# A change to a kernel

A Trainium2 kernel in raw Bass. Each change is traced through the code before it is run; then its result is given, and at the end why.

## The inputs

From the reference program:

~~~python
D_MODEL = 1024
BATCH = 1
SEQ = 512
DEPTH = 2
DEC_BATCH = 8
DEC_SEQ = 1
PAST_LEN = 4096
PAGE_SIZE = 128
R_HEADS = 4
R_DK = 128
R_DV = 128
G_HEADS = 4
G_EXP = 128
G_DV = 128
M_INNER = 2 * D_MODEL
M_HEADS = 4
M_DH = M_INNER // M_HEADS
M_CONV = 4
QKV_BLOCK = 4
D_FF = 2816
CHUNK = 64
EPS = 1e-6
ROPE_BASE = 10000.0
N_EVEN = (DEPTH + 1) // 2
N_ODD = DEPTH // 2
EVEN_IN = 2 * R_HEADS * (R_DK + R_DV) + 2 * G_HEADS * (G_EXP + G_DV)
EVEN_OUT = R_HEADS * R_DV + G_HEADS * G_DV
kernel_name = 'hybrid_retention_hgrn2_mlstm_macaron_step'
~~~

The reference program's inputs, by name, type and shape:

~~~text
x_prompt: float32 [1, 512, 1024]
x_sample: float32 [8, 1, 1024]
state_ret: float32 [8, 1, 4, 128, 128]
state_hgrn: float32 [8, 1, 4, 128, 128]
state_mlstm_C: float32 [8, 1, 4, 512, 512]
state_mlstm_n: float32 [8, 1, 4, 512]
state_mlstm_m: float32 [8, 1, 4]
state_mlstm_conv: float32 [8, 1, 3, 2048]
norm_g: float32 [2, 3, 1024]
final_norm_g: float32 [1024]
ffn_w_gate: float32 [2, 2, 1024, 2816]
ffn_w_up: float32 [2, 2, 1024, 2816]
ffn_w_down: float32 [2, 2, 2816, 1024]
ev_w_in: float32 [1, 1024, 4096]
ev_w_out: float32 [1, 1024, 1024]
ret_norm_g: float32 [1, 4, 128]
hg_norm_g: float32 [1, 4, 128]
hg_lb_logits: float32 [3, 512]
ml_w_in: float32 [1, 1024, 4096]
ml_conv_w: float32 [1, 4, 2048]
ml_conv_b: float32 [1, 2048]
ml_w_q: float32 [1, 512, 4, 4]
ml_w_k: float32 [1, 512, 4, 4]
ml_w_v: float32 [1, 512, 4, 4]
ml_w_ig: float32 [1, 6144, 4]
ml_b_ig: float32 [1, 4]
ml_w_fg: float32 [1, 6144, 4]
ml_b_fg: float32 [1, 4]
ml_norm_g: float32 [1, 4, 512]
ml_skip: float32 [1, 2048]
ml_w_down: float32 [1, 2048, 1024]
~~~

## The kernel

This version passes the check below. Parts that the changes do not touch are left out, as marked.

~~~python
import math
from contextlib import ExitStack
import numpy as np
import concourse.bass as bass
from concourse import mybir
F32 = mybir.dt.float32
F32R = mybir.dt.float32r
U32 = mybir.dt.uint32
ALU = mybir.AluOpType
ACT = mybir.ActivationFunctionType
AX = mybir.AxisListType
P = 128
DM = 1024
KD = DM // P
TP = 512
NS = 8
T = TP + NS
HT = T // 2
NC = TP // P
# ... lines 20 to 22 left out
NH = 4
MI = 2048
KM = MI // P
DH = MI // NH
PAST = 4096
EPS = 1e-6
# ... lines 29 to 32 left out
V_CW, V_CB, V_MG, V_SK = 0, 64, 80, 96
V2_ROWS = 112
C_ID, C_CAUS, C_BD, C_SEL, C_EYE = 0, 128, 256, 288, 800
C_PERS = C_EYE + NS * NS
# ... lines 37 to 42 left out
def shape_tables():
    pers = np.zeros((P, C_PERS), np.float32)
# ... lines 45 to 73 left out
def hybrid_trunk(nc, a, o):
    ctx = ExitStack()
    with ctx:
        sems = {}
        def S(name):
            if name not in sems:
                sems[name] = ctx.enter_context(nc.semaphore("s_" + name))
            return sems[name]
# ... lines 82 to 86 left out
        def place(name, shape, dt=F32, at=None):
            size = (int(np.prod(shape[1:])) * 4 + 31) // 32 * 32
            offset = cur[0] if at is None else at
            if at is None:
                cur[0] += size
            assert offset + size <= avail, (name, offset + size, avail)
            return nc.alloc_sbuf_tensor_at("m_" + name, list(shape), dt, offset=base + offset)
        x = place("x", [P, KD, T])
        pers = place("pers", [P, C_PERS])
        vec1 = place("vec1", [P, V1_ROWS])
        vec2 = place("vec2", [P, V2_ROWS])
        ones = place("ones", [P, P])
        lbv = place("lbv", [P, 8, NH])
        acc = place("acc", [P, T])
        rstd = place("rstd", [P, T])
        tmp = [place(f"tmp{i}", [P, T]) for i in range(4)]
# ... lines 103 to 144 left out
        xm = place("xm", [P, KM, T])
        xc = place("xc", [P, KM, T])
        zz = place("zz", [P, KM, T])
# ... lines 148 to 151 left out
        c_stage = place("c_stage", [NS * 3, MI], at=tail)
        gwr = place("gwr", [P, 2, 3, KM, 4, 4], at=h_end)
        gwp = place("gwp", [P, KM, 4, 4], at=h_end + 6144)
        assert h_end + 6144 + 1024 <= h_at + 3 * KM * T * 4
        y_hi = place("y_hi", [P, KM, T], F32R, at=h_at)
        y_lo = place("y_lo", [P, KM, T], F32R, at=h_at + KM * T * 4)
        n_row = place("n_row", [NH, 2, TP])
        n_tok = place("n_tok", [NS * NH, DH])
# ... lines 160 to 173 stand in the diff
        k_tok = place("k_tok", [P, NC, DH])
        m_vtok = place("m_vtok", [P, NC, DH])
        assert cur[0] <= n_end
        cur[0] = w_at
        CR = 8
# ... lines 179 to 193 stand in the diff
            return ps[:, 2 * i:2 * i + 2, 0:HT]
        def two(ap):
            return ap.rearrange("p (a b) -> p a b", a=2)
        ident = pers[:, C_ID:C_ID + P]
# ... lines 198 to 208 left out
        def _(sp):
            sp.dma_start(pers[:, :], a["c_pers"]).then_inc(S("ld_pers"), 16)
# ... lines 211 to 219 left out
            for r0, src, i in rows:
                sp.dma_start(v_stage[r0:r0 + src.shape[0], i, :], src).then_inc(S("ld_vec"), 16)
            for c in range(NC):
                sp.dma_start(x_tok[:, c, :], a["x_prompt"][0, c * P:(c + 1) * P, :]).then_inc(S("ld_x"), 16)
            sp.dma_start(x_tok[0:NS, NC, :], a["x_sample"][:, 0, :]).then_inc(S("ld_x"), 16)
            def load(u, slot, src, kt, first=False):
                if not first:
                    sp.wait_ge(S("w_lo"), u - 1)
# ... lines 228 to 251 left out
            sp.wait_ge(S("w_mm"), first_unit["out_e"])
            for r, name in enumerate(("state_ret", "state_hgrn")):
                if r:
                    sp.wait_ge(S("st_sent"), 16)
                sp.dma_start(st_in[:, :, :], a[name].rearrange("b n h k v -> k (b n h) v")).then_inc(S("ld_st"), 16)
            sp.wait_ge(S("st_sent"), 32)
# ... lines 258 to 261 left out
            sp.wait_ge(S("w_mm"), first_unit["out_o"])
            sp.wait_ge(S("conv_sent"), 16 * 3)
# ... lines 264 to 266 left out
            for n in range(NH * NS * 4 + CR):
                if n >= CR:
                    sp.wait_ge(S("c_new"), n - CR + 1)
                    sp.dma_start(o["C_s"][memory(n - CR)], c_ring[:, n % CR, :]).then_inc(S(f"c_slot{n % CR}"), 16)
                m = n - 2
                if n < CR:
                    m = n
                elif n < CR + 2 or m >= NH * NS * 4:
                    continue
                if m >= CR:
                    sp.wait_ge(S(f"c_slot{m % CR}"), 32 * (m // CR))
                    sp.wait_ge(S("c_q"), m - CR + 1)
# ... lines 279 to 286 stand in the diff
        def _(pool):
            nc.gpsimd.memset(ones[:, :], 1.0).then_inc(S("ones"), 1)
            pool.wait_ge(S("x_add"), 2 * KD)
            pool.dma_start(tab[:, :], a["c_even"]).then_inc(S("ld_tab"), 16)
            for h in range(2 * NH):
                pool.wait_ge(S("st_out"), h + 1)
                pool.dma_start(o[("ret_p", "hgrn_p")[h // NH]][0, 0, h % NH], st_out[:, h, :]).then_inc(S("st_p_sent"), 16)
            for r, name in enumerate(("ret_s", "hgrn_s")):
                pool.wait_ge(S("st_new"), NS * NH * (r + 1))
                pool.wait_ge(S("st_q"), r + 1)
                pool.dma_start(o[name].rearrange("b n h k v -> k (b n h) v"), st_in[:, :, :]).then_inc(S("st_sent"), 16)
# ... lines 298 to 312 left out
            pool.dma_start(o["conv_s"][:, 0, 0:2, :], a["state_mlstm_conv"][:, 0, 1:3, :]).then_inc(S("conv_sent"), 16)
            pool.wait_ge(S("conv_o"), 4)
            pool.dma_start(o["conv_p"][0, 0], conv_o[0:3, :]).then_inc(S("conv_sent"), 16)
            pool.dma_start(o["conv_s"][:, 0, 2, :], conv_o[3:11, :]).then_inc(S("conv_sent"), 16)
            with nc.allow_non_contiguous_dma(reason="a few numbers"):
# ... lines 318 to 327 stand in the diff
            for c in range(5):
                rows = P if c < NC else NS
# ... lines 330 to 336 stand in the diff
            done = [0]
            def link(ins):
                done[0] += 1
                ins.then_inc(S("act_own"), 1)
                act.wait_ge(S("act_own"), done[0])
            def hi(u, j, kt, first=False):
# ... lines 343 to 345 left out
                nc.scalar.activation(w_hi[:, j % 2, 0:kt * P], w_raw[:, j % 2, 0:kt * P], ACT.Copy).then_inc(S("w_hi"), 1)
            def norm(s, last=False):
                act.wait_ge(S("var"), s + 1)
                nc.scalar.activation(rstd[:, :], rstd[:, :], ACT.Sqrt).then_inc(S("std"), 1)
                for k in range(KD):
                    if not last:
                        act.wait_ge(S("xn_f"), KD * s + k + 1)
                        nc.scalar.activation(n_hi[:, k, :], tmp[k % 2][:, :], ACT.Copy).then_inc(S("xn_hi"), 1)
            def square(xs, d, dd):
                act.wait_ge(S("x_add"), KD * xs + d + 1)
                act.wait_ge(S("ones"), 1)
                nc.scalar.activation(tmp[2 + dd][:, :], x[:, bass.ds(d, 1), :].rearrange("p a t -> p (a t)"), ACT.Square)\
                    .then_inc(S("x_sq"), 1)
            def up(n):
                u0, f0 = first_unit[f"up{n}"], KF * n
                def body(i, last=False, first=False):
                    for c in range(2):
                        hi(u0 + 4 * i + 2 * c + 1, 2 * c + 1, KD, first and c == 0)
                        act.wait_ge(S("w_mm"), u0 + 4 * i + 2 * c + 1)
                        nc.scalar.activation(two(tmp[c][:, :]), pair(2 * c), ACT.Silu).then_inc(S("silu"), 1)
                        hi(u0 + 4 * i + 2 * c + 2, (2 * c + 2) % 4, KU if last and c == 1 else KD)
                        act.wait_ge(S("h_f"), f0 + 2 * i + c + 1)
                        act.wait_ge(S("ones"), 1)
                        nc.scalar.activation(h_hi[:, bass.ds(2 * i + c, 1), :].rearrange("p a t -> p (a t)"), tmp[2 + c][:, :],
                                             ACT.Copy).then_inc(S("h_hi"), 1)
# ... lines 371 to 397 left out
            for u in range(32):
# ... lines 399 to 403 left out
                if g < 2:
                    if u >= 2:
                        act.wait_ge(S("e_rot"), u - 1)
                    dst = (rq, rk)[g]
# ... lines 408 to 414 left out
                else:
                    dst, func = {2: (rv, ACT.Copy), 3: (rg, ACT.Silu), 4: (gq, ACT.Silu), 6: (gi, ACT.Copy),
# ... lines 417 to 455 left out
            for t in range(2 * NH + 2):
# ... lines 457 to 463 left out
                if 1 <= t <= 2 * NH:
                    act.wait_ge(S("hn_v"), t)
                    nc.scalar.activation(tmp[2 + (t - 1) % 2][:, :], tmp[2 + (t - 1) % 2][:, :], ACT.Sqrt).then_inc(S("hn_sd"), 1)
                if t >= 2:
                    act.wait_ge(S("hn_y"), t - 1)
                    nc.scalar.activation(n_hi[:, t - 2, :], (rv, gi)[(t - 2) // NH][:, (t - 2) % NH, :], ACT.Copy).then_inc(S("hn_hi"), 1)
# ... lines 470 to 479 left out
            nc.scalar.activation(cbuf[:, :, :], ps[:, 7, 0:KM * NS * 3].rearrange("p (k c) -> p k c", k=KM), ACT.Copy).then_inc(S("cbuf"), 1)
            u0 = first_unit["in_o"]
            for u in range(32):
                if u < 31:
                    hi(u0 + u + 1, (u + 1) % 4, KD)
                if 1 <= u <= KM:
                    act.wait_ge(S("o_cv"), u)
                    nc.scalar.activation(xc[:, u - 1, :], tmp[(u - 1) % 2][:, :], ACT.Silu).then_inc(S("o_xc"), 1)
                act.wait_ge(S("w_mm"), u0 + u + 1)
                if u < KM:
                    nc.scalar.activation(two(xm[:, u, :]), pair(u % 4), ACT.Copy).then_inc(S("o_ev"), 1)
                else:
                    nc.scalar.activation(two(zz[:, u - KM, :]), pair(u % 4), ACT.Silu).then_inc(S("o_z"), 1)
            act.wait_ge(S("gt_f"), 1)
            link(nc.scalar.activation(gx4, lf4, ACT.Abs))
            link(nc.scalar.activation(gx4, gx4, ACT.Exp, scale=-1.0))
            nc.scalar.activation(gx4, gx4, ACT.Ln, bias=1.0).then_inc(S("gt_l"), 1)
            act.wait_ge(S("gt_m"), 1)
            nc.scalar.activation(n_row[:, 1, :], n_row[:, 1, :], ACT.Exp).then_inc(S("gt_e"), 1)
# ... lines 499 to 505 stand in the diff
            for i in range(4):
# ... lines 507 to 520 stand in the diff
                act.wait_ge(S("o_wc"), h + 1)
                for c in range(NC):
                    act.wait_ge(S("o_tok"), 5 * h + c + 1)
# ... lines 524 to 530 stand in the diff
                    last = nc.scalar.activation(m_e[:, 0:P], m_d, ACT.Exp, bias=gc[:, c, h:h + 1])
# ... lines 532 to 561 stand in the diff
            hi(first_unit["out_o"], 0, KM // 2)
            down("out_o", KM // 2, 2, KD)
            norm(5)
# ... lines 565 to 574 left out
        def _(dve):
            done = [0]
            v = nc.vector
            def link(ins):
                done[0] += 1
                ins.then_inc(S("dve_own"), 1)
                dve.wait_ge(S("dve_own"), done[0])
            def lo(u, j, kt):
                dve.wait_ge(S("w_hi"), u + 1)
                v.tensor_tensor(w_lo[:, j % 2, 0:kt * P], w_raw[:, j % 2, 0:kt * P],
                                w_hi[:, j % 2, 0:kt * P].bitcast(F32), ALU.subtract).then_inc(S("w_lo"), 1)
            def acc_clear(xs):
                if xs:
                    dve.wait_ge(S("ssq"), xs)
                v.memset(acc[:, :], 0.0).then_inc(S("x_acc"), 1)
            def acc_add(xs, d, dd):
                dve.wait_ge(S("x_sq"), KD * xs + d + 1)
                dve.wait_ge(S("x_acc"), (KD + 1) * xs + d + 1)
                v.tensor_tensor(acc[:, :], acc[:, :], tmp[2 + dd][:, :], ALU.add).then_inc(S("x_acc"), 1)
            def norm(s, last=False):
                dve.wait_ge(S("ssq"), s + 1)
                v.tensor_scalar(two(rstd[:, :]), pair(3), 1.0 / DM, EPS, ALU.mult, ALU.add).then_inc(S("var"), 1)
# ... lines 597 to 677 left out
            for u in range(32):
# ... lines 679 to 681 left out
                if g < 2:
                    dve.wait_ge(S("e_sw"), u + 1)
                    dst, s = (rq, rk)[g][:, h, :], (1.0, float(P) ** -0.5)[g]
# ... lines 685 to 693 left out
            for h in range(NH):
# ... lines 695 to 697 left out
                at = 0
# ... lines 699 to 707 left out
            for h in range(NH):
# ... lines 709 to 755 left out
                for c in range(1, NC):
                    dst = e_s[:, c, :] if c < NC - 1 else st_out[:, NH + h, :]
# ... lines 758 to 823 left out
            for u in range(32):
# ... lines 825 to 841 left out
                if u == KM + 2:
                    dve.wait_ge(S("gt_mm"), 1)
                    v.tensor_copy(two(g8), pair(3)[0:NS]).then_inc(S("gt_g8"), 1)
                    dve.wait_ge(S("gt_fg"), 1)
                    dve.wait_ge(S("ld_b4"), 48)
                    v.tensor_scalar(two(lf4), pair(3)[0:NH], b4[:, 1:2], None, ALU.add).then_inc(S("gt_f"), 1)
# ... lines 848 to 851 left out
            link(v.tensor_tensor_scan(bb, ones[0:NH, 0:1].to_broadcast([NH, TP]), lf4[:, 0:TP], 0.0, ALU.mult, ALU.add))
            link(v.tensor_tensor(gg4, gg4, bb, ALU.subtract))
            link(v.tensor_tensor_scan(n_row[:, 0, :], gg4, gg4, 0.0, ALU.max, ALU.max))
            v.tensor_tensor(b4[:, 2:3], bb[:, TP - 1:TP], n_row[:, 0, TP - 1:TP], ALU.add)
            link(v.scalar_tensor_tensor(n_row[:, 1, :], bb, -1.0, n_row[:, 0, :], ALU.mult, ALU.subtract))
            link(v.tensor_scalar(n_row[:, 0, :], n_row[:, 0, :], -1.0, None, ALU.mult))
            link(v.tensor_tensor(m4[:, 5, :], lf4[:, TP:T], m4[:, 0, :], ALU.add))
            link(v.tensor_tensor(m4[:, 1, :], m4[:, 5, :], gi4[:, TP:T], ALU.max))
            link(v.tensor_tensor(m4[:, 2, :], m4[:, 5, :], m4[:, 1, :], ALU.subtract))
# ... lines 861 to 888 stand in the diff
                    dve.wait_ge(S("o_e"), NC * h + c + 1)
                    dve.wait_ge(S("o_s"), NC * h + c + 1)
                    v.tensor_tensor(m_p[:, at:at + n], ps[:, 4 + c % 2, 0:n], m_e[:, 0:n], ALU.mult).then_inc(S("o_p"), 1)
                    at += n
# ... lines 893 to 944 stand in the diff
            up(3)
            down("dn3", KU, 2, None, 0.5)
            norm(6, True)
        @block.tensor
        def _(pe):
            mm = nc.tensor.matmul
# ... lines 951 to 961 left out
            def norm(s):
                pe.wait_ge(S("ones"), 1)
# ... lines 964 to 1000 left out
            for h in range(NH):
# ... lines 1002 to 1014 left out
                at = 0
# ... lines 1016 to 1103 left out
            pe.wait_ge(S("o_xc"), KM)
# ... lines 1105 to 1121 left out
            pe.wait_ge(S("o_z"), KM)
# ... lines 1123 to 1129 left out
            nc.tensor.transpose(ps[0:NS, 2, 0:NH], m4[:, 3, :], ident[0:NH, 0:NH])
            sel = lambda h: pers[0:NH, C_SEL + h * P:C_SEL + (h + 1) * P]
            for h in range(NH):
                last = mm(ps[:, 3, h * 3 * NS:(h + 1) * 3 * NS], sel(h), m4[:, 2:5, :].rearrange("p r b -> p (r b)"), start=True, stop=True)
            last.then_inc(S("gt_c"), 1)
            for i in range(4):
                for j in range(4):
                    last = nc.tensor.transpose(ps[0:11, 4 + i, j * P:(j + 1) * P], xm[:, 4 * i + j, TP - 3:T], ident)
# ... lines 1138 to 1155 stand in the diff
                    cols = slice(c * P, (c + 1) * P) if c < NC else slice(TP, T)
                    m = P if c < NC else NS
                    if c == NC:
                        pe.wait_ge(S("o_tke"), 5 * h + c)
                    for j in range(4):
                        js = slice(j * P, (j + 1) * P)
                        if c < NC:
# ... lines 1163 to 1233 stand in the diff
            down("dn3", KU, 2, h_hi, h_lo, "h_lo", 3 * KF)
            norm(6)
            pe.wait_ge(S("xn_f"), KD * 7)
            for c in range(5):
# ... lines 1238 to 1263 left out
~~~

## The check

Each version is built for the chip and then run in the instruction-level simulator with its race detector on. The run must end, and the outputs must be finite and agree with the reference within bounds. A version can fail by a data race, a semaphore race, a deadlock, NaN or inf, wrong values, a read of memory that it has not written, or a refusal by the build. The simulator fills memory that was never written with NaN and refuses most reads of bytes that still belong to an earlier tile. The race detector takes semaphore waits and drains, with what follows from them, as order. Queue order serves between TensorE's matmuls and transposes, except in the row-tile case below; on another engine it does not order a compute instruction's write after an earlier compute instruction's read, whatever the distance. It also counts as data races, when nothing orders them, two engines on one PSUM bank and 32-partition quadrant, reads included; two matmuls from different row tiles of one tiling mode into one bank and quadrant; and two Pool instructions in which different Q7 cores both read or both write the same 16 partitions, the cores being counted from each operand's start partition. A wait on an engine's compute instruction covers its earlier compute instructions. Most reads of SBUF or PSUM bytes last written under another tensor's name are refused, padding included.

## Change 1, to the kernel above

~~~diff
--- before.py
+++ after.py
@@ -160,14 +160,15 @@
         gc = place("gc", [P, NC, NH])
         wcol = place("wcol", [P, NC])
         ab = place("ab", [P, NH, 3, NS])
-        ws8 = place("ws8", [NS, NH])
+        ws8 = place("ws8", [64, NH])
         m4 = place("m4", [NH, 6, NS])
         b4 = place("b4", [NH, 4])
         nt = place("nt", [P, 4, NS * NH])
         npo = place("npo", [P, NH * 4])
         npt = place("npt", [NH * 4, P])
         pn = place("pn", [P, 4, NS])
-        rd8 = place("rd8", [P, NS])
+        rd8 = place("rd8", [P, NH, NS])
+        mks = place("mks", [P, 2, 4, NS])
         cur[0] = n_at
         mq = place("mq", [P, 4, T])
         mk = place("mk", [P, 4, T])
@@ -179,15 +180,16 @@
         c_ring = place("c_ring", [P, CR, DH])
         bd = place("bd", [P, 3, 4, P])
         m_p = place("m_p", [P, 1280])
-        st_c = place("st_c", [P, DH])
-        v8 = place("v8", [NS, DH])
-        h8 = place("h8", [NS, DH])
+        st_c = place("st_c", [P, 2, DH])
+        r8 = place("r8", [P, DH])
+        v8 = [r8[32 * i:32 * i + NS, :] for i in range(2)]
+        h8 = r8[64:64 + NS, :]
         assert cur[0] <= w_end
         conv_o = place("conv_o", [11, MI], at=w_at)
         g8, gi4, lf4, gx4 = tmp[0][0:NS, :], tmp[1][0:NH, :], tmp[2][0:NH, :], tmp[3][0:NH, :]
         m_e, negm_b, gu_b = tmp[1][:, 0:TP], tmp[2][:, 0:TP], tmp[3][:, 0:TP]
         qm = acc[:, 0:4 * NS * NS].rearrange("p (k b c) -> p k b c", k=4, b=NS)
-        selw = acc[0:NS, 256:256 + P]
+        selw = [acc[32 * i:32 * i + NS, 256:256 + P] for i in range(2)]
         m_d = acc[:, 384:384 + P]
         ps = ctx.enter_context(nc.psum_tensor("ps", [P, 8, 512], F32))
         def pair(i):
@@ -279,8 +281,9 @@
                 sp.dma_start(c_ring[:, m % CR, :], a["state_mlstm_C"][memory(m)]).then_inc(S(f"c_slot{m % CR}"), 16)
             for i in range(CR):
                 sp.wait_ge(S(f"c_slot{i}"), 32 * (NH * NS * 4 // CR))
-            sp.wait_ge(S("o_yl"), KM)
-            sp.wait_ge(S("cp_sent"), 16 * KM)
+            sp.wait_ge(S("o_yl"), KM + 1)
+            for i in range(2):
+                sp.wait_ge(S(f"cp_sent{i}"), 16 * KM // 2)
             down("out_o", a["ml_w_down"][0], KM // 2)
             ffn(3)
         @block.gpsimd
@@ -318,10 +321,12 @@
                 pool.wait_ge(S("m_out"), 1)
                 pool.dma_start(o["m_p"].rearrange("b n h -> (n h) b"), b4[:, 2:3]).then_inc(S("sent"), 16)
                 pool.dma_start(o["m_s"].rearrange("b n h -> (n h) b"), m4[:, 1, :]).then_inc(S("sent"), 16)
-            for h in range(NH):
-                for k in range(4):
-                    pool.wait_ge(S("c_out"), 4 * h + k + 1)
-                    pool.dma_start(o["C_p"][0, 0, h, k * P:(k + 1) * P, :], st_c[:, :]).then_inc(S("cp_sent"), 16)
+            pool.wait_ge(S("gt_cc"), 1)
+            for n in range(NH * NS * 4):
+                h, b = n // (4 * NS), n // 4 % NS
+                pool.wait_ge(S(f"c_slot{n % CR}"), 32 * (n // CR) + 16)
+                nc.gpsimd.tensor_scalar(c_ring[:, n % CR, :], c_ring[:, n % CR, :], ab[:, h, 0, b:b + 1], None, ALU.mult)\
+                    .then_inc(S("c_dec"), 1)
             pool.wait_ge(S("n_out"), 2)
             pool.dma_start(o["n_p"].rearrange("b n h (k p) -> (b n h k) p", p=P), npt[:, :]).then_inc(S("sent"), 16)
             pool.dma_start(o["n_s"].rearrange("b n h k -> (b n h) k"), n_tok[:, :]).then_inc(S("sent"), 16)
@@ -330,7 +335,7 @@
                 dst = o["y_prompt"][0, c * P:(c + 1) * P, :] if c < NC else o["y_sample"][:, 0, :]
                 pool.wait_ge(S("y_out"), 2 * (c + 1))
                 pool.dma_start(dst, y_tok[0:rows, c, :]).then_inc(S("sent"), 16)
-            for name, n in (("sent", 9), ("st_p_sent", 8), ("st_sent", 2), ("conv_sent", 3), ("cp_sent", 16)):
+            for name, n in (("sent", 9), ("st_p_sent", 8), ("st_sent", 2), ("conv_sent", 3), ("cp_sent0", KM // 2), ("cp_sent1", KM // 2)):
                 pool.wait_ge(S(name), 16 * n)
         @block.scalar
         def _(act):
@@ -499,7 +504,8 @@
             nc.scalar.activation(m4[:, 2:5, :], m4[:, 2:5, :], ACT.Exp).then_inc(S("gt_e"), 1)
             act.wait_ge(S("gt_c"), 1)
             nc.scalar.activation(gc[:, :, :], ps[:, 1, 0:NC * NH].rearrange("p (c h) -> p c h", c=NC), ACT.Copy)
-            nc.scalar.activation(ws8[:, :], ps[0:NS, 2, 0:NH], ACT.Copy)
+            for i in range(2):
+                nc.scalar.activation(ws8[32 * i:32 * i + NS, :], ps[0:NS, 2, 0:NH], ACT.Copy)
             nc.scalar.activation(ab[:, :, :, :], ps[:, 3, 0:NH * 3 * NS].rearrange("p (h r b) -> p h r b", h=NH, r=3), ACT.Copy)
             nc.scalar.activation(nt[:, :, :], ps[:, 0, 0:P].rearrange("p (k n) -> p k n", k=4), ACT.Copy).then_inc(S("gt_cc"), 1)
             act.wait_ge(S("gt_cc"), 1)
@@ -507,14 +513,36 @@
                 act.wait_ge(S("conv_tr"), i + 1)
                 nc.scalar.activation(conv_o[:, i * 512:(i + 1) * 512], ps[0:11, 4 + i, :], ACT.Copy).then_inc(S("conv_o"), 1)
             KS = DH ** -0.5
+            def y_high(k):
+                act.wait_ge(S("o_y"), k + 1)
+                if k < KM:
+                    nc.scalar.activation(y_hi[:, k, 0:TP], tmp[2 + k % 2][:, 0:TP], ACT.Copy).then_inc(S("o_yh"), 1)
+                else:
+                    nc.scalar.activation(y_hi[:, :, TP:T], tmp[2][:, 0:KM * NS].rearrange("p (k b) -> p k b", k=KM), ACT.Copy)\
+                        .then_inc(S("o_yh"), 1)
+            def sample_rows(h):
+                act.wait_ge(S("c_q"), NS * 4 * (h + 1))
+                nc.scalar.activation(h8, ps[0:NS, 7, :], ACT.Copy).then_inc(S("o_h8e"), 1)
+            def new_state(h, k):
+                n = 4 * h + k
+                act.wait_ge(S("o_c"), n + 1)
+                if n >= 2:
+                    act.wait_ge(S(f"cp_sent{n % 2}"), 16 * (n // 2))
+                nc.scalar.activation(st_c[:, n % 2, :], ps[:, k % 2, :], ACT.Copy).then_inc(S("c_out"), 1)
+                act.wait_ge(S("c_out"), n + 1)
+                act.dma_start(o["C_p"][0, 0, h, k * P:(k + 1) * P, :], st_c[:, n % 2, :]).then_inc(S(f"cp_sent{n % 2}"), 16)
             for h in range(NH):
                 for t in range(8):
                     act.wait_ge(S("o_qk"), 8 * h + t + 1)
                     dst = (mq, mk)[t % 2]
-                    nc.scalar.activation(two(dst[:, t // 2, :]), pair(t % 4), ACT.Copy, scale=(1.0, KS)[t % 2]).then_inc(S("o_qke"), 1)
+                    nc.scalar.activation(two(dst[:, t // 2, :]), pair(t % 3), ACT.Copy, scale=(1.0, KS)[t % 2]).then_inc(S("o_qke"), 1)
+                    if h and t in (1, 2, 5, 7):
+                        y_high(4 * (h - 1) + (1, 2, 5, 7).index(t))
                 act.wait_ge(S("o_row"), h + 1)
-                nc.scalar.activation(negm_b, ps[:, 6, :], ACT.Copy).then_inc(S("o_nm"), 1)
-                nc.scalar.activation(gu_b, ps[:, 7, :], ACT.Copy)
+                if h:
+                    act.wait_ge(S("o_yl"), 4 * h)
+                nc.scalar.activation(negm_b, ps[:, 4, :], ACT.Copy).then_inc(S("o_nm"), 1)
+                nc.scalar.activation(gu_b, ps[:, 5, :], ACT.Copy)
                 act.wait_ge(S("o_nm"), h + 1)
                 link(nc.scalar.activation(wcol[:, :], gc[:, :, h], ACT.Exp, bias=negm_b[:, TP - 1:TP]))
                 nc.scalar.activation(wcol[:, :], wcol[:, :], ACT.Copy, scale=KS).then_inc(S("o_wc"), 1)
@@ -524,7 +552,9 @@
                     nc.scalar.activation(k_tok[:, c, :], ps[:, 2 * (c % 2), :], ACT.Copy, scale=wcol[:, c:c + 1])
                     nc.scalar.activation(m_vtok[:, c, :], ps[:, 2 * (c % 2) + 1, :], ACT.Copy).then_inc(S("o_tke"), 1)
                 act.wait_ge(S("o_tok"), 5 * h + 5)
-                nc.scalar.activation(v8[:, :], ps[0:NS, 1, :], ACT.Copy).then_inc(S("o_tke"), 1)
+                nc.scalar.activation(v8[h % 2], ps[0:NS, 1, :], ACT.Copy).then_inc(S("o_tke"), 1)
+                if h:
+                    sample_rows(h - 1)
                 for c in range(NC):
                     n = TP - c * P
                     act.wait_ge(S("o_dm"), NC * h + c + 1)
@@ -532,30 +562,28 @@
                     if n > P:
                         last = nc.scalar.activation(m_e[:, P:n], negm_b[:, (c + 1) * P:TP], ACT.Exp, bias=gc[:, c, h:h + 1])
                     last.then_inc(S("o_e"), 1)
-                for k in range(4):
-                    act.wait_ge(S("o_c"), 4 * h + k + 1)
-                    if 4 * h + k:
-                        act.wait_ge(S("cp_sent"), 16 * (4 * h + k))
-                    nc.scalar.activation(st_c[:, :], ps[:, k % 2, :], ACT.Copy).then_inc(S("c_out"), 1)
-                act.wait_ge(S("o_n"), h + 1)
-                nc.scalar.activation(npo[:, 4 * h:4 * h + 4], ps[:, 2, 0:4], ACT.Copy).then_inc(S("o_ne"), 1)
-                for n in range(h * NS * 4, (h + 1) * NS * 4):
-                    b = n // 4 % NS
-                    act.wait_ge(S(f"c_slot{n % CR}"), 32 * (n // CR) + 16)
-                    nc.scalar.activation(c_ring[:, n % CR, :], c_ring[:, n % CR, :], ACT.Copy, scale=ab[:, h, 0, b:b + 1])\
-                        .then_inc(S("c_dec"), 1)
-                act.wait_ge(S("c_q"), NS * 4 * (h + 1))
-                nc.scalar.activation(h8[:, :], ps[0:NS, 7, :], ACT.Copy).then_inc(S("o_h8e"), 1)
                 for j in range(4):
+                    if j == 2:
+                        new_state(h, 0)
+                        new_state(h, 1)
                     act.wait_ge(S("o_cen"), 4 * h + j + 1)
                     if j >= 2:
                         act.wait_ge(S("o_ss"), 4 * h + j - 1)
-                    nc.scalar.activation(tmp[j % 2][:, :], xm[:, 4 * h + j, :], ACT.Square).then_inc(S("o_sq"), 1)
+                    nc.scalar.activation(tmp[j % 2][:, 0:TP], xm[:, 4 * h + j, 0:TP], ACT.Square).then_inc(S("o_sq"), 1)
+                act.wait_ge(S("o_n"), h + 1)
+                nc.scalar.activation(npo[:, 4 * h:4 * h + 4], ps[:, 2, 0:4], ACT.Copy).then_inc(S("o_ne"), 1)
                 act.wait_ge(S("o_v"), h + 1)
-                nc.scalar.activation(rstd[:, :], rstd[:, :], ACT.Sqrt).then_inc(S("o_sd"), 1)
-                for j in range(4):
-                    act.wait_ge(S("o_y"), 4 * h + j + 1)
-                    nc.scalar.activation(y_hi[:, 4 * h + j, :], tmp[2 + j % 2][:, :], ACT.Copy).then_inc(S("o_yh"), 1)
+                nc.scalar.activation(rstd[:, 0:TP], rstd[:, 0:TP], ACT.Sqrt).then_inc(S("o_sd"), 1)
+                new_state(h, 2)
+                new_state(h, 3)
+            for j in range(4):
+                y_high(KM - 4 + j)
+            sample_rows(NH - 1)
+            act.wait_ge(S("o_cen"), 4 * NH + 1)
+            nc.scalar.activation(tmp[0][:, 0:KM * NS].rearrange("p (k b) -> p k b", k=KM), xm[:, :, TP:T], ACT.Square).then_inc(S("o_sq"), 1)
+            act.wait_ge(S("o_v"), NH + 1)
+            nc.scalar.activation(rstd[:, 0:NH * NS], rstd[:, 0:NH * NS], ACT.Sqrt).then_inc(S("o_sd"), 1)
+            y_high(KM)
             act.wait_ge(S("n_tr"), 1)
             nc.scalar.activation(npt[:, :], ps[0:NH * 4, 0, 0:P], ACT.Copy).then_inc(S("n_out"), 1)
             nc.scalar.activation(n_tok[:, :], ps[0:NS * NH, 1, :], ACT.Copy).then_inc(S("n_out"), 1)
@@ -861,28 +889,74 @@
             v.tensor_tensor(m4[:, 3, :], gi4[:, TP:T], m4[:, 1, :], ALU.subtract).then_inc(S("m_out"), 1)
             v.tensor_scalar(m4[:, 4, :], m4[:, 1, :], -1.0, None, ALU.mult).then_inc(S("gt_m"), 1)
             dve.wait_ge(S("gt_cc"), 1)
-            for h in range(NH):
+            def block_diag(h):
+                if h:
+                    dve.wait_ge(S("o_tok"), 5 * h)
                 for i in range(3):
                     ins = v.tensor_tensor(bd[:, i, :, :].rearrange("p k (n o) -> p k n o", o=4),
                                           w4[:, i, 4 * h:4 * h + 4, :].rearrange("p k (a o) -> p k a o", a=1).to_broadcast([P, 4, 32, 4]),
                                           pers[:, C_BD:C_BD + 32].rearrange("p (a n b) -> p a n b", a=1, b=1).to_broadcast([P, 4, 32, 4]),
                                           ALU.mult)
                 ins.then_inc(S("o_bd"), 1)
-                dve.wait_ge(S("o_qke"), 8 * (h + 1))
+            def spread_weights(h, b):
+                r = 32 * (h % 2)
+                v.tensor_scalar(selw[h % 2], ident[r:r + NS, r + b:r + b + 1].to_broadcast([NS, P]), ws8[r:r + NS, h:h + 1],
+                                None, ALU.mult).then_inc(S("o_sw"), 1)
+            def samples(h, b):
+                dve.wait_ge(S("o_vb"), NS * h + b + 1)
+                if b + 1 < NS:
+                    spread_weights(h, b + 1)
+                for k in range(4):
+                    n = (h * NS + b) * 4 + k
+                    dve.wait_ge(S("c_dec"), n + 1)
+                    v.scalar_tensor_tensor(c_ring[:, n % CR, :], ps[:, 6, :], mks[:, h % 2, k, b:b + 1],
+                                           c_ring[:, n % CR, :], ALU.mult, ALU.add).then_inc(S("c_new"), 1)
+            def output(k):
+                t = tmp[2 + k % 2][:, 0:TP]
+                if k % 4 >= 2:
+                    dve.wait_ge(S("o_yl"), k - 1)
+                link(v.scalar_tensor_tensor(t, xm[:, k, 0:TP], vec2[:, V_MG + k:V_MG + k + 1], rstd[:, 0:TP], ALU.mult, ALU.mult))
+                link(v.scalar_tensor_tensor(t, xc[:, k, 0:TP], vec2[:, V_SK + k:V_SK + k + 1], t, ALU.mult, ALU.add))
+                v.tensor_tensor(t, t, zz[:, k, 0:TP], ALU.mult).then_inc(S("o_y"), 1)
+                dve.wait_ge(S("o_yh"), k + 1)
+                v.tensor_tensor(y_lo[:, k, 0:TP], t, y_hi[:, k, 0:TP].bitcast(F32), ALU.subtract).then_inc(S("o_yl"), 1)
+            block_diag(0)
+            for h in range(NH + 1):
+                if h:
+                    dve.wait_ge(S("o_sd"), h)
+                    link(v.reciprocal(rstd[:, 0:TP], rstd[:, 0:TP]))
+                    output(4 * h - 4)
+                    output(4 * h - 3)
+                    samples(h - 1, 6)
+                    output(4 * h - 2)
+                    output(4 * h - 1)
+                if h < NH:
+                    dve.wait_ge(S("o_qke"), 8 * (h + 1))
+                    nh = nt[:, :, :].rearrange("p k (b h) -> p k b h", h=NH)[:, :, :, h]
+                    w3 = lambda r: ab[:, h, r:r + 1, :].to_broadcast([P, 4, NS])
+                    v.tensor_copy(mks[:, h % 2], mk[:, :, TP:T])
+                    link(v.tensor_tensor(pn[:, :, :], mk[:, :, TP:T], w3(1), ALU.mult))
+                    link(v.tensor_tensor(nh, nh, w3(0), ALU.mult))
+                    link(v.tensor_tensor(nh, nh, pn[:, :, :], ALU.add))
+                    v.tensor_tensor(pn[:, :, :], mq[:, :, TP:T], nh, ALU.mult).then_inc(S("o_pn"), 1)
+                    def diagonal(c):
+                        v.tensor_tensor(m_d, negm_b[:, c * P:(c + 1) * P], pers[:, C_CAUS:C_CAUS + P], ALU.add).then_inc(S("o_dm"), 1)
+                    dve.wait_ge(S("o_nm"), h + 1)
+                    diagonal(0)
+                if h:
+                    samples(h - 1, 7)
+                    dve.wait_ge(S("o_h8t"), h)
+                    v.tensor_tensor(xm[:, 4 * h - 4:4 * h, TP:T], ps[:, 6, 0:4 * NS].rearrange("p (k b) -> p k b", k=4),
+                                    rd8[:, h - 1:h, :].to_broadcast([P, 4, NS]), ALU.mult).then_inc(S("o_hs"), 1)
+                if h == NH:
+                    break
+                if h:
+                    dve.wait_ge(S("c_q"), NS * 4 * h)
                 for k in range(4):
                     ins = v.tensor_tensor(qm[:, k], mq[:, k:k + 1, TP:T].to_broadcast([P, NS, NS]),
                                           pers[:, C_EYE:C_EYE + NS * NS].rearrange("p (b c) -> p b c", b=NS), ALU.mult)
                 ins.then_inc(S("o_qm"), 1)
-                nh = nt[:, :, :].rearrange("p k (b h) -> p k b h", h=NH)[:, :, :, h]
-                w3 = lambda r: ab[:, h, r:r + 1, :].to_broadcast([P, 4, NS])
-                link(v.tensor_tensor(pn[:, :, :], mk[:, :, TP:T], w3(1), ALU.mult))
-                link(v.tensor_tensor(nh, nh, w3(0), ALU.mult))
-                link(v.tensor_tensor(nh, nh, pn[:, :, :], ALU.add))
-                v.tensor_tensor(pn[:, :, :], mq[:, :, TP:T], nh, ALU.mult).then_inc(S("o_pn"), 1)
-                def diagonal(c):
-                    v.tensor_tensor(m_d, negm_b[:, c * P:(c + 1) * P], pers[:, C_CAUS:C_CAUS + P], ALU.add).then_inc(S("o_dm"), 1)
-                dve.wait_ge(S("o_nm"), h + 1)
-                diagonal(0)
+                spread_weights(h, 0)
                 at = 0
                 for c in range(NC):
                     n = TP - c * P
@@ -893,52 +967,54 @@
                     if c + 1 < NC:
                         dve.wait_ge(S("o_p"), NC * h + c + 1)
                         diagonal(c + 1)
+                    if c % 2:
+                        samples(h, c // 2)
+                if h + 1 < NH:
+                    block_diag(h + 1)
                 dve.wait_ge(S("o_den"), h + 1)
-                link(v.scalar_tensor_tensor(m_e, ps[:, 6, :], -1.0, gu_b, ALU.mult, ALU.max))
-                link(v.tensor_tensor(m_e, ps[:, 6, :], m_e, ALU.max))
+                link(v.scalar_tensor_tensor(m_e, ps[:, 4, :], -1.0, gu_b, ALU.mult, ALU.max))
+                link(v.tensor_tensor(m_e, ps[:, 4, :], m_e, ALU.max))
                 link(v.reciprocal(m_e, m_e))
                 for j in range(4):
                     dve.wait_ge(S("o_num"), 4 * h + j + 1)
                     v.tensor_tensor(xm[:, 4 * h + j, 0:TP], ps[:, j, :], m_e, ALU.mult).then_inc(S("o_h"), 1)
+                    if j % 2:
+                        samples(h, 2 + j // 2)
+                dve.wait_ge(S("o_mu"), h + 1)
+                link(v.tensor_scalar(tmp[3][:, 0:TP], ps[:, 4, :], -1.0 / DH, None, ALU.mult))
+                for j in range(4):
+                    v.tensor_tensor(xm[:, 4 * h + j, 0:TP], xm[:, 4 * h + j, 0:TP], tmp[3][:, 0:TP], ALU.add).then_inc(S("o_cen"), 1)
+                samples(h, 4)
                 dve.wait_ge(S("o_ds"), h + 1)
-                link(v.scalar_tensor_tensor(rd8[:, :], ps[:, 6, 0:NS], -1.0, ab[:, h, 2, :], ALU.mult, ALU.max))
-                link(v.tensor_tensor(rd8[:, :], ps[:, 6, 0:NS], rd8[:, :], ALU.max))
-                link(v.reciprocal(rd8[:, :], rd8[:, :]))
-                def row(b):
-                    if NS * h + b:
-                        dve.wait_ge(S("o_vb"), NS * h + b)
-                    v.tensor_scalar(selw, ident[0:NS, b:b + 1].to_broadcast([NS, P]), ws8[:, h:h + 1], None, ALU.mult).then_inc(S("o_sw"), 1)
-                row(0)
-                for b in range(NS):
-                    if b + 1 < NS:
-                        row(b + 1)
-                    dve.wait_ge(S("o_vb"), NS * h + b + 1)
-                    for k in range(4):
-                        n = (h * NS + b) * 4 + k
-                        dve.wait_ge(S("c_dec"), n + 1)
-                        v.scalar_tensor_tensor(c_ring[:, n % CR, :], ps[:, 4 + b % 2, :], mk[:, k, TP + b:TP + b + 1],
-                                               c_ring[:, n % CR, :], ALU.mult, ALU.add).then_inc(S("c_new"), 1)
-                dve.wait_ge(S("o_h8t"), h + 1)
-                v.tensor_tensor(xm[:, 4 * h:4 * h + 4, TP:T], ps[:, 3, 0:4 * NS].rearrange("p (k b) -> p k b", k=4),
-                                rd8[:, :].rearrange("p (a b) -> p a b", a=1).to_broadcast([P, 4, NS]), ALU.mult).then_inc(S("o_hs"), 1)
-                dve.wait_ge(S("o_mu"), h + 1)
-                link(v.tensor_scalar(two(tmp[3][:, :]), pair(0), -1.0 / DH, None, ALU.mult))
-                for j in range(4):
-                    v.tensor_tensor(xm[:, 4 * h + j, :], xm[:, 4 * h + j, :], tmp[3][:, :], ALU.add).then_inc(S("o_cen"), 1)
+                link(v.scalar_tensor_tensor(rd8[:, h, :], ps[:, 3, 0:NS], -1.0, ab[:, h, 2, :], ALU.mult, ALU.max))
+                link(v.tensor_tensor(rd8[:, h, :], ps[:, 3, 0:NS], rd8[:, h, :], ALU.max))
+                link(v.reciprocal(rd8[:, h, :], rd8[:, h, :]))
                 dve.wait_ge(S("o_ss"), 4 * (h + 1))
-                v.tensor_scalar(two(rstd[:, :]), pair(1), 1.0 / DH, EPS, ALU.mult, ALU.add).then_inc(S("o_v"), 1)
-                dve.wait_ge(S("o_sd"), h + 1)
-                link(v.reciprocal(rstd[:, :], rstd[:, :]))
-                for j in range(4):
-                    t, k = tmp[2 + j % 2][:, :], 4 * h + j
-                    dve.wait_ge(S("o_cen"), 4 * (h + 1))
-                    if j >= 2:
-                        dve.wait_ge(S("o_yl"), k - 1)
-                    link(v.scalar_tensor_tensor(t, xm[:, k, :], vec2[:, V_MG + k:V_MG + k + 1], rstd[:, :], ALU.mult, ALU.mult))
-                    link(v.scalar_tensor_tensor(t, xc[:, k, :], vec2[:, V_SK + k:V_SK + k + 1], t, ALU.mult, ALU.add))
-                    v.tensor_tensor(t, t, zz[:, k, :], ALU.mult).then_inc(S("o_y"), 1)
-                    dve.wait_ge(S("o_yh"), k + 1)
-                    v.tensor_tensor(y_lo[:, k, :], t, y_hi[:, k, :].bitcast(F32), ALU.subtract).then_inc(S("o_yl"), 1)
+                v.tensor_scalar(rstd[:, 0:TP], ps[:, 5, :], 1.0 / DH, EPS, ALU.mult, ALU.add).then_inc(S("o_v"), 1)
+                samples(h, 5)
+            dve.wait_ge(S("o_mu"), NH + 1)
+            hb = tmp[3][:, 0:NH * NS]
+            link(v.tensor_scalar(hb, ps[:, 4, 0:NH * NS], -1.0 / DH, None, ALU.mult))
+            over = lambda s: s.rearrange("p (h a b) -> p h a b", h=NH, a=1).to_broadcast([P, NH, 4, NS])
+            tiles = lambda s: s[:, :, TP:T].rearrange("p (h j) b -> p h j b", h=NH)
+            v.tensor_tensor(tiles(xm), tiles(xm), over(hb), ALU.add).then_inc(S("o_cen"), 1)
+            dve.wait_ge(S("o_ss"), 4 * NH + 1)
+            rs = rstd[:, 0:NH * NS]
+            v.tensor_scalar(rs, ps[:, 5, 0:NH * NS], 1.0 / DH, EPS, ALU.mult, ALU.add).then_inc(S("o_v"), 1)
+            dve.wait_ge(S("o_sd"), NH + 1)
+            link(v.reciprocal(rs, rs))
+            flat = tmp[2][:, 0:KM * NS]
+            y4 = flat.rearrange("p (h j b) -> p h j b", h=NH, j=4)
+            y3 = flat.rearrange("p (k b) -> p k b", k=KM)
+            s3 = tmp[3][:, KM * NS:2 * KM * NS].rearrange("p (k b) -> p k b", k=KM)
+            by_tile = lambda c: vec2[:, c:c + KM].rearrange("p (k a) -> p k a", a=1).to_broadcast([P, KM, NS])
+            link(v.tensor_tensor(y4, tiles(xm), over(rs), ALU.mult))
+            v.tensor_tensor(s3, xc[:, :, TP:T], by_tile(V_SK), ALU.mult)
+            link(v.tensor_tensor(y3, y3, by_tile(V_MG), ALU.mult))
+            link(v.tensor_tensor(y3, y3, s3, ALU.add))
+            v.tensor_tensor(y3, y3, zz[:, :, TP:T], ALU.mult).then_inc(S("o_y"), 1)
+            dve.wait_ge(S("o_yh"), KM + 1)
+            v.tensor_tensor(y_lo[:, :, TP:T], y3, y_hi[:, :, TP:T].bitcast(F32), ALU.subtract).then_inc(S("o_yl"), 1)
             lo(first_unit["out_o"], 0, KM // 2)
             down("out_o", KM // 2, 2, KD, 1.0)
             norm(5)
@@ -1138,18 +1214,45 @@
                 last.then_inc(S("conv_tr"), 1)
             pe.wait_ge(S("conv_o"), 4)
             pe.wait_ge(S("gt_cc"), 1)
+            def spread(h, b):
+                pe.wait_ge(S("o_sw"), NS * h + b + 1)
+                if b:
+                    pe.wait_ge(S("c_new"), 4 * (NS * h + b))
+                elif h:
+                    pe.wait_ge(S("o_hs"), h)
+                mm(ps[:, 6, :], selw[h % 2], v8[h % 2], start=True, stop=True).then_inc(S("o_vb"), 1)
+            def samples(h, b):
+                if b + 1 < NS:
+                    spread(h, b + 1)
+                for k in range(4):
+                    n = (h * NS + b) * 4 + k
+                    pe.wait_ge(S("c_new"), n + 1)
+                    mm(ps[0:NS, 7, :], qm[:, k, b, :], c_ring[:, n % CR, :], start=b == 0 and k == 0,
+                       stop=b == NS - 1 and k == 3).then_inc(S("c_q"), 1)
+            def sample_columns(h):
+                pe.wait_ge(S("o_h8e"), h + 1)
+                for j in range(4):
+                    last = nc.tensor.transpose(ps[:, 6, j * NS:(j + 1) * NS], h8[:, j * P:(j + 1) * P], ident[64:64 + NS, 64:64 + NS])
+                last.then_inc(S("o_h8t"), 1)
             for h in range(NH):
                 pe.wait_ge(S("o_bd"), h + 1)
                 for t in range(8):
                     j = t // 2
-                    if t >= 4:
-                        pe.wait_ge(S("o_qke"), 8 * h + t - 3)
+                    if t == 0 and h:
+                        pe.wait_ge(S("c_out"), 4 * h)
+                    if t == 1 and h:
+                        pe.wait_ge(S("o_ne"), h)
+                        pe.wait_ge(S("o_v"), h)
+                    if t >= 3:
+                        pe.wait_ge(S("o_qke"), 8 * h + t - 2)
                     for i in range(2):
-                        last = mm(pair(t % 4)[:, i, :], bd[:, t % 2, j, :], xc[:, 4 * h + j, i * HT:(i + 1) * HT], start=True, stop=True)
+                        last = mm(pair(t % 3)[:, i, :], bd[:, t % 2, j, :], xc[:, 4 * h + j, i * HT:(i + 1) * HT], start=True, stop=True)
                     last.then_inc(S("o_qk"), 1)
+                    if h and t == 3:
+                        samples(h - 1, 6)
                 pe.wait_ge(S("o_qke"), 8 * (h + 1))
-                mm(ps[:, 6, :], sel(h), n_row[:, 0, :], start=True, stop=True)
-                mm(ps[:, 7, :], sel(h), n_row[:, 1, :], start=True, stop=True).then_inc(S("o_row"), 1)
+                mm(ps[:, 4, :], sel(h), n_row[:, 0, :], start=True, stop=True)
+                mm(ps[:, 5, :], sel(h), n_row[:, 1, :], start=True, stop=True).then_inc(S("o_row"), 1)
                 for c in range(5):
                     if c >= 2:
                         pe.wait_ge(S("o_tke"), 5 * h + c - 1)
@@ -1163,71 +1266,79 @@
                             mm(ps[0:m, 2 * (c % 2), js], xc[:, 4 * h + j, cols], bd[:, 1, j, :], start=True, stop=True)
                         last = mm(ps[0:m, 2 * (c % 2) + 1, js], xm[:, 4 * h + j, cols], bd[:, 2, j, :], start=True, stop=True)
                     last.then_inc(S("o_tok"), 1)
+                    if h and c == 3:
+                        samples(h - 1, 7)
+                pe.wait_ge(S("o_tke"), 5 * (h + 1))
+                if h:
+                    sample_columns(h - 1)
+                spread(h, 0)
+                pe.wait_ge(S("o_qm"), h + 1)
                 for c in range(NC):
                     if c >= 2:
                         pe.wait_ge(S("o_p"), NC * h + c - 1)
                     for j in range(4):
                         last = mm(ps[:, 4 + c % 2, 0:TP - c * P], mk[:, j, c * P:(c + 1) * P], mq[:, j, c * P:TP], start=j == 0, stop=j == 3)
                     last.then_inc(S("o_s"), 1)
-                pe.wait_ge(S("o_tke"), 5 * (h + 1))
+                samples(h, 0)
                 pe.wait_ge(S("o_p"), NC * (h + 1))
                 for v in range(-1, 4):
                     at = 0
                     for c in range(NC):
                         l = ones[:, :] if v < 0 else m_vtok[:, c, v * P:(v + 1) * P]
-                        last = mm(ps[:, 6 if v < 0 else v, c * P:TP], l, m_p[:, at:at + TP - c * P], start=c == 0, stop=c == NC - 1)
+                        last = mm(ps[:, 4 if v < 0 else v, c * P:TP], l, m_p[:, at:at + TP - c * P], start=c == 0, stop=c == NC - 1)
                         at += TP - c * P
                     last.then_inc(S("o_den" if v < 0 else "o_num"), 1)
-                pe.wait_ge(S("o_h"), 4 * (h + 1))
-                for k in range(4):
+                    if v == 1:
+                        samples(h, 1)
+                samples(h, 2)
+                def state(k):
                     if k >= 2:
                         pe.wait_ge(S("c_out"), 4 * h + k - 1)
                     for c in range(NC):
                         last = mm(ps[:, k % 2, :], k_tok[:, c, k * P:(k + 1) * P], m_vtok[:, c, :], start=c == 0, stop=c == NC - 1)
                     last.then_inc(S("o_c"), 1)
+                pe.wait_ge(S("o_h"), 4 * (h + 1))
+                for j in range(4):
+                    last = mm(ps[:, 4, :], ones[:, :], xm[:, 4 * h + j, 0:TP], start=j == 0, stop=j == 3)
+                last.then_inc(S("o_mu"), 1)
+                samples(h, 3)
+                state(0)
+                state(1)
                 for k in range(4):
                     for c in range(NC):
                         last = mm(ps[:, 2, k:k + 1], k_tok[:, c, k * P:(k + 1) * P], ones[:, 0:1], start=c == 0, stop=c == NC - 1)
                 last.then_inc(S("o_n"), 1)
                 pe.wait_ge(S("o_pn"), h + 1)
                 for k in range(4):
-                    last = mm(ps[:, 6, 0:NS], ones[:, :], pn[:, k, :], start=k == 0, stop=k == 3)
+                    last = mm(ps[:, 3, 0:NS], ones[:, :], pn[:, k, :], start=k == 0, stop=k == 3)
                 last.then_inc(S("o_ds"), 1)
-                def spread(b):
-                    pe.wait_ge(S("o_sw"), NS * h + b + 1)
-                    mm(ps[:, 4 + b % 2, :], selw, v8[:, :], start=True, stop=True).then_inc(S("o_vb"), 1)
-                spread(0)
-                pe.wait_ge(S("o_qm"), h + 1)
-                for b in range(NS):
-                    if b + 1 < NS:
-                        spread(b + 1)
-                    for k in range(4):
-                        n = (h * NS + b) * 4 + k
-                        pe.wait_ge(S("c_new"), n + 1)
-                        last = mm(ps[0:NS, 7, :], qm[:, k, b, :], c_ring[:, n % CR, :], start=b == 0 and k == 0, stop=b == NS - 1 and k == 3)
-                        last.then_inc(S("c_q"), 1)
-                pe.wait_ge(S("o_h8e"), h + 1)
-                for j in range(4):
-                    last = nc.tensor.transpose(ps[:, 3, j * NS:(j + 1) * NS], h8[:, j * P:(j + 1) * P], ident[0:NS, 0:NS])
-                last.then_inc(S("o_h8t"), 1)
-                pe.wait_ge(S("o_hs"), h + 1)
-                pe.wait_ge(S("c_out"), 4 * (h + 1))
-                for j in range(4):
-                    for i in range(2):
-                        last = mm(pair(0)[:, i, :], ones[:, :], xm[:, 4 * h + j, i * HT:(i + 1) * HT], start=j == 0, stop=j == 3)
-                last.then_inc(S("o_mu"), 1)
-                pe.wait_ge(S("o_ne"), h + 1)
                 for j in range(4):
                     pe.wait_ge(S("o_sq"), 4 * h + j + 1)
-                    for i in range(2):
-                        last = mm(pair(1)[:, i, :], ones[:, :], tmp[j % 2][:, i * HT:(i + 1) * HT], start=j == 0, stop=j == 3)
-                    last.then_inc(S("o_ss"), 1)
+                    mm(ps[:, 5, :], ones[:, :], tmp[j % 2][:, 0:TP], start=j == 0, stop=j == 3).then_inc(S("o_ss"), 1)
+                samples(h, 4)
+                state(2)
+                state(3)
+                samples(h, 5)
+            samples(NH - 1, 6)
+            samples(NH - 1, 7)
+            sample_columns(NH - 1)
+            pe.wait_ge(S("o_v"), NH)
+            pe.wait_ge(S("o_hs"), NH)
+            for j in range(4):
+                last = mm(ps[:, 4, 0:NH * NS], ones[:, :], xm[:, j::4, TP:T], start=j == 0, stop=j == 3)
+            last.then_inc(S("o_mu"), 1)
+            pe.wait_ge(S("o_sq"), 4 * NH + 1)
+            sq = tmp[0][:, 0:KM * NS].rearrange("p (k b) -> p k b", k=KM)
+            for j in range(4):
+                last = mm(ps[:, 5, 0:NH * NS], ones[:, :], sq[:, j::4, :], start=j == 0, stop=j == 3)
+            last.then_inc(S("o_ss"), 1)
+            pe.wait_ge(S("c_out"), 4 * NH)
             nc.tensor.transpose(ps[0:NH * 4, 0, 0:P], npo[:, :], ident)
             for k in range(4):
                 last = nc.tensor.transpose(ps[0:32, 1, k * P:(k + 1) * P], nt[:, k, :], ident)
             last.then_inc(S("n_tr"), 1)
             pe.wait_ge(S("n_out"), 2)
-            pe.wait_ge(S("o_yl"), KM)
+            pe.wait_ge(S("o_yl"), KM + 1)
             down("out_o", KM // 2, 2, y_hi, y_lo, None, 0)
             norm(5)
             up(3, 5)
~~~

### Trace

1. Hunks in order.
 - Allocation: `ws8` gets 64 rows, `rd8` a head axis, `mks` is new. `st_c` gets two slots, `r8` holds both `v8` and `h8`, and `selw` becomes two views of `acc`.
 - SP: its last waits become `o_yl` KM+1 and `cp_sent0/1`.
 - Pool: the C_p stores leave it, and the decay of `c_ring` (`c_dec`) enters it.
 - ACT: `ws8` is written twice. `y_high`, `sample_rows` and `new_state` are new, the C_p DMAs are issued here, and rows move to banks 4 and 5.
 - DVE: samples are spread through the head, `output` is delayed by one head, and all sample columns are normalised together at the end.
 - PE: q/k use `pair(t % 3)`, samples own banks 6 and 7, and the tail has `j::4` matmuls.

2. Space. The old w-region sum is `st_c` 2048 + `v8` 2048 + `h8` 2048 = 6144 bytes. The new one is 4096 + 2048 = 6144, so `assert cur[0] <= w_end` sees the same number. Elsewhere `rd8` goes from 32 to 128 bytes and `mks` adds 256, 352 in all. The total is in left-out lines.

3. Partition bases. For odd h, `selw[1]`, `ident[32:40, 32+b]` and `ws8[32:40]` all start at 32, as does `v8[1]`. `h8` and `ident[64:72, 64:72]` both start at 64. ACT writes both `ws8` copies before `gt_cc`, which DVE waits for. No operand mixes quadrants in SBUF.

4. Do row tiles collide in bank 6? The spreads use row tile 0 or 32, the h8 transposes 64. Spread(h,7) precedes `c_new`, then `c_q`, then `o_h8e`, which `sample_columns` waits for. The next spread(h+1,0) waits `o_hs` h+1, and DVE raises that after `o_h8t`. Every change of row tile has a semaphore chain across it.

5. Bank 6 between PE and DVE: spread(h,b) waits `c_new` >= 4*(8h+b). For h=0, b=1 that is 4, all four reads of b=0. For h=1, b=0 the wait is `o_hs` 1, after samples(0,7). For h=3, b=7 it is 124. Each write follows the last read.

6. Bank 7 starts at b=0, k=0 and accumulates 32 matmuls per head, with nothing else written there. ACT reads it at `c_q` 32(h+1), and PE restarts it only after `sample_columns` has waited `o_h8e`. The interleaved dense matmuls use other banks, so no start flag clears its bits.

7. Banks 0 to 5. At t=0 the wait is `c_out` 4h. At t=1 it is `o_ne` h and `o_v` h; the latter follows DVE's `rd8` reads of bank 3 and its reads of banks 4 and 5, so t=2 is covered too. t=3 waits `o_qke` 8h+1. Might the scores in bank 5 meet ACT's `gu_b` read? PE first waits `o_tke` 5(h+1), later on ACT than that read. Denominator in 4 waits `o_p`; means in 4 wait `o_h`; state(0) and state(1) also stand behind `o_h`.

8. Can the sample chain deadlock? Head 0: PE issues spread(0,0), scores 0 and 1, then waits `o_p` for c=2. DVE does c=0 and c=1, then samples(0,0), whose `o_vb` 1 is already issued. PE samples(0,0) issues spread(0,1) after `o_sw` 2 and `c_new` 4. DVE samples(0,1) follows c=3. PE samples(0,1) sits after v=1, before v=2, and DVE samples(0,2) needs `o_vb` 3 after j=1. Samples 3, 4 and 5 match in the same way: PE samples(h,3) follows `o_mu`, and PE samples(h,4) supplies `o_vb` 6 before DVE's samples(h,5).

9. Crossing to head 1: PE issues t=0..3, then samples(0,6), which needs DVE past outputs 0 and 1. Those need `y_high(0)` and `y_high(1)`, at ACT t=1 and t=2, already fed. Outputs 2 and 3 use t=5 and t=7, after PE leaves samples(0,6). ACT's row copy waits `o_yl` 4, then raises `o_nm`; DVE writes diagonal(0) and runs samples(0,7), while PE reaches them after token c=3. `sample_rows(0)` comes after ACT's v8 copy, so PE's `o_tke` 10 does not depend on it. No cycle closes.

10. The ring: SP's load of tile m needs `c_new` m-5 and `c_q` m-7. For m=27 these are 22 and 20, both met before samples 6. Pool waits `c_slot3` >= 32*3+16 = 112: three load-store pairs plus the load; the fourth store needs `c_new` 28, after that decay. Pool's loop waits `gt_cc` for `ab`. All its operands are SBUF from partition 0, and `c_dec` orders DVE.

11. C_p stores: n=2 waits `cp_sent0` 16, n=15 waits `cp_sent1` 112. ACT waits `c_out` n+1 before each DMA. One DMA is in flight per semaphore, final 128 each. The Trainium skill's page on DMA asks for one semaphore per in-flight slot, which this is.

12. Reused SBUF.
 - `bd` for h+1 waits `o_tok` 5(h+1).
 - PE's q/k of h+1 waits `o_bd` h+2, raised after DVE's reads of `mq` and `mk`, so ACT cannot overwrite them early. `mks` keeps the sample keys for b=6 and 7, in alternating slots; links stand between its write and its use.
 - `qm` waits `c_q` 32h.
 - `selw` for b+1 waits `o_vb` of b.
 - `tmp[2]` and `tmp[3]` as rows wait `o_yl` 4h; output into them follows `o_sd`, raised after `o_v`, later than the centring reads.
 - `tmp[1]` is squared after `o_cen` 4h+2, past the last read of `m_e`.

13. Tail. Could `hb` overwrite `tmp[3]` while y_lo of 15 still reads it on DVE? Queue order would not serve there. DVE waits `o_mu` 5, PE issues that after `o_hs` 4, and `o_hs` 4 is a later DVE instruction than that read. The chain holds, and also for `flat`, `s3` and `rs`. `s3` is unlinked, but the next link waits on a later DVE instruction. The counts `o_cen` 17, `o_sq` 17, `o_ss` 17, `o_v` 5, `o_sd` 5 and `o_yh` 17 each have a matching increment.

14. Values and shapes: column h*8+b of bank 4 sums tiles 4h+j from `xm[:, j::4, TP:T]`, 32 numbers into 32. `over` broadcasts them over j in the same order. `y_hi` and `y_lo` are written for 0:TP and TP:T, all 520 columns. The operand with two free dimensions against a flat output has equal size; how the builder checks this is not printed. `tiles` and `over` have three free dimensions, like the old `bd` operands. PE's last transposes wait `c_out` 16, which covers `npo`.

15. No fault was found. The riskiest new access is the write of `hb` over `tmp[3]`, closed by `dve.wait_ge(S("o_mu"), NH + 1)` through `pe.wait_ge(S("o_hs"), NH)`. What remains is the unseen space total and the builder's view of the `j::4` operand. The forecast is that this version passes.

Verdict before the run: it passes the check (chance of passing: 86 in 100).

### Result

The version passed the check.

## Why change 1 passed

A near version failed with a semaphore race:

~~~text
SemaphoreRace: Activation (I-3145) waits for semaphore $121 s_cp_sent >= 16, which can be met by Activation (I-3128) (incremented it to 16) and also by Activation (I-3132) (incremented it to 32): on hardware the wait may pass after either.
~~~

From that version to this one:

~~~diff
--- before.py
+++ after.py
@@ -283,5 +283,6 @@
                 sp.wait_ge(S(f"c_slot{i}"), 32 * (NH * NS * 4 // CR))
             sp.wait_ge(S("o_yl"), KM + 1)
-            sp.wait_ge(S("cp_sent"), 16 * KM)
+            for i in range(2):
+                sp.wait_ge(S(f"cp_sent{i}"), 16 * KM // 2)
             down("out_o", a["ml_w_down"][0], KM // 2)
             ffn(3)
@@ -335,5 +336,5 @@
                 pool.wait_ge(S("y_out"), 2 * (c + 1))
                 pool.dma_start(dst, y_tok[0:rows, c, :]).then_inc(S("sent"), 16)
-            for name, n in (("sent", 9), ("st_p_sent", 8), ("st_sent", 2), ("conv_sent", 3), ("cp_sent", 16)):
+            for name, n in (("sent", 9), ("st_p_sent", 8), ("st_sent", 2), ("conv_sent", 3), ("cp_sent0", KM // 2), ("cp_sent1", KM // 2)):
                 pool.wait_ge(S(name), 16 * n)
         @block.scalar
@@ -527,8 +528,8 @@
                 act.wait_ge(S("o_c"), n + 1)
                 if n >= 2:
-                    act.wait_ge(S("cp_sent"), 16 * (n - 1))
+                    act.wait_ge(S(f"cp_sent{n % 2}"), 16 * (n // 2))
                 nc.scalar.activation(st_c[:, n % 2, :], ps[:, k % 2, :], ACT.Copy).then_inc(S("c_out"), 1)
                 act.wait_ge(S("c_out"), n + 1)
-                act.dma_start(o["C_p"][0, 0, h, k * P:(k + 1) * P, :], st_c[:, n % 2, :]).then_inc(S("cp_sent"), 16)
+                act.dma_start(o["C_p"][0, 0, h, k * P:(k + 1) * P, :], st_c[:, n % 2, :]).then_inc(S(f"cp_sent{n % 2}"), 16)
             for h in range(NH):
                 for t in range(8):
~~~

The easiest place to break is `new_state`, which now has two `st_c` slots and so up to two C_p stores in flight. Before reusing slot n % 2, ACT must know that store n-2 has finished.

In the near version both slots counted on one semaphore. For n=2 it waited `cp_sent` >= 16 * (2 - 1) = 16, with stores 0 and 1 both issued. The message says so: the wait for `s_cp_sent >= 16` "can be met by" I-3128, which made it 16, and also by I-3132, which made it 32. These are likely the stores of n=0 and n=1. No wait orders store 1's increments after store 0's, so the wait did not prove that slot 0 was free.

The passing lines give each slot its own semaphore. `act.wait_ge(S(f"cp_sent{n % 2}"), 16 * (n // 2))` asks 16 of `cp_sent0` at n=2, which only store 0 can have supplied; at n=15 it asks 112 of `cp_sent1`, the seven stores 1 to 13. Store n is issued only after that wait, so one store per semaphore is in flight. SP and Pool wait for 128 on each, eight stores times 16.

The rule comes from the message and from the Trainium skill's DMA page: one semaphore per in-flight slot, since two DMAs sharing one can satisfy a wait early.

On a chip. No chip run of this version is shown, and a pass in the simulator leaves that open.

The trace in hindsight. Step 11 decided it: "One DMA is in flight per semaphore", with 16, 112 and 128 recounted as right. Step 4 asks only about bank 6, and there its sentence "Every change of row tile has a semaphore chain across it" holds. The pass settles the space total and the acceptance of the `j::4` operand, both left open in steps 2, 14 and 15. Step 2 rested on left-out lines.

To carry over. When a staging buffer goes from one slot to two and its DMAs may be in flight together, check that each slot's reuse wait counts a semaphore on which every increment the wait does not count is ordered after the wait or after the increments it counts; a semaphore that only that slot's DMAs increment, one in flight at a time, gives this.
